# A change to a kernel

A Trainium2 kernel in raw Bass. Each change is traced through the code before it is run; then its result is given, and at the end why.

## The inputs

From the reference program:

~~~python
D_MODEL = 2048
BATCH = 1
SEQ = 256
DEPTH = 2
HEAD_DIM = 128
D_MIX = D_MODEL
N_HEADS_A = 10
N_HEADS_B = 6
N_HEADS_C = 8
N_HEADS_D = 8
IDX_HEADS = 16
IDX_DIM = 64
TOPK_MAX = 256
DILATED = ((128, 1), (512, 4), (2048, 16))
BLOCK = 128
ROPE_THETA = 10000.0
EPS = 1e-6
A_Q = N_HEADS_A * HEAD_DIM
IDX_Q = IDX_HEADS * IDX_DIM
B_W = N_HEADS_B * HEAD_DIM
C_W = N_HEADS_C * HEAD_DIM
D_W = N_HEADS_D * HEAD_DIM
SPLIT0 = (A_Q, HEAD_DIM, HEAD_DIM, IDX_Q, IDX_DIM, IDX_HEADS, B_W, B_W, B_W, D_MIX)
SPLIT1 = (C_W, C_W, C_W, D_W, D_W, D_W, N_HEADS_D, D_MIX)
IN0 = sum(SPLIT0)
IN1 = sum(SPLIT1)
F32 = jnp.float32
DEPTH_2 = 1
MIX_WIDTH = D_MODEL
NSA_HEADS = 8
NSA_KV_HEADS = 2
HEAD_DIM_2 = MIX_WIDTH // 2 // NSA_HEADS
NSA_WIDTH = NSA_HEADS * HEAD_DIM_2
GQA_GROUP = NSA_HEADS // NSA_KV_HEADS
KV_WIDTH = NSA_KV_HEADS * HEAD_DIM_2
ROPE_DIM = HEAD_DIM_2 // 4
ROPE_THETA_2 = 500000.0
CMP_LEN = 32
CMP_STRIDE = 16
CMP_HIDDEN = 2 * HEAD_DIM_2
SEL_LEN = 64
N_GATES = 3
def setup_inputs(seed=0):
    out = dict(first_inputs(seed))
    for name, value in second_inputs(seed + 1).items():
        if name != "x":
            out[name + "_2"] = value
    return out
def setup_inputs(seed=0):
    import zlib
    import numpy as np
    out = dict(_drawn_inputs(seed))
    spreads = {}
    factors = {'norm0': 3.512,
     'norm1': 4.839,
     'ff1_pre_g_2': 4.094,
     'ff1_post_g_2': 5.879,
     'mix_pre_g_2': 3.349,
     'mix_post_g_2': 13.265,
     'cmp_pos_k_2': 6.599,
     'nsa_gate_b_2': 46.309,
     'rg_b_a_2': 54.633,
     'rg_b_i_2': 40.988,
     'attn_out_g_2': 26.37,
     'rec_out_g_2': 26.669,
     'ff2_pre_g_2': 22.841,
     'ff2_post_g_2': 36.728,
     'ple_pre_g_2': 34.367,
     'ple_post_g_2': 25.248,
     'cmp_pos_v_2': 5.906,
     'conv_b_2': 4.946}
    for name, (base, spread) in spreads.items():
        noise = np.random.default_rng([zlib.crc32(name.encode()), seed]).standard_normal(out[name].shape)
        drawn = base * np.exp(spread * noise) if base else spread * noise
        out[name] = __import__('jax').numpy.asarray(drawn.astype(out[name].dtype))
    for name, factor in factors.items():
        out[name] = (out[name] * factor).astype(out[name].dtype)
    return out
~~~

## The kernel

This version passes the check below. Parts that the changes do not touch are left out, as marked.

~~~python
from contextlib import ExitStack
import numpy as np
import concourse.bass as bass
from concourse import mybir
F32 = mybir.dt.float32
F32R = mybir.dt.float32r
I32 = mybir.dt.int32
ACT = mybir.ActivationFunctionType
ALU = mybir.AluOpType
AX_X = mybir.AxisListType.X
P = 128
SEQ = 256
NT = SEQ // P
D = 2048
KC = D // P
BW = 512
# ... lines 17 to 19 left out
PARTS = 2
# ... lines 21 to 31 left out
QA, KA, VA, IQ, IK, IW, QB, KB, VB, G0 = 0, 1280, 1408, 1536, 2560, 2624, 2640, 3408, 4176, 4944
# ... lines 33 to 65 left out
def build(nc, t):
    blocks, units_of, block_of = [], {}, {}
    def plan(w, c0, widths, chunks=KC):
        first = len(blocks)
        for width in widths:
            in_turn([(w, c0, width, [(k, min(UC, chunks - k)) for k in range(0, chunks, UC)])])
            c0 += width
        return first
    def plan_other(units):
        return in_turn([(None, 0, 0, [None] * units)])
    def in_turn(several, turns=None):
        first = len(blocks)
        blocks.extend((None,) + b for b in several)
        if turns is None:
            turns = [n for n, b in enumerate(several) for _ in b[3]]
        for n in turns:
            b = first + n
            units_of.setdefault(b, []).append(len(block_of))
            block_of[len(block_of)] = (b, len(units_of[b]) - 1)
        for b in range(first, len(blocks)):
            blocks[b] = (units_of[b][0],) + blocks[b][1:]
        return first
    def out_blocks(w):
        k = [(c, UC) for c in range(0, KC, UC)]
        first = in_turn([(w, 0, BW, k), (w, BW, BW, k)], [0, 1] * 4)
# ... lines 91 to 101 left out
    def quarter(chunks):
        return [(k, UC) for k in chunks]
    MIX_COMPRESSED = plan(t["w_in_2"], ZKC, [BW])
    MIX_REC = plan(t["w_in_2"], ZG, [352])
    MIX_TOGETHER = in_turn([(t["w_in_2"], ZG + 352, 348, quarter(range(0, KC, UC))), (None, 0, 0, [None] * 4),
                            (t["w_in_2"], ZG + 700, 348, quarter(range(0, KC, UC))), (None, 0, 0, [None] * 4),
                            (t["w_in_2"], ZY, BW, quarter(range(0, KC, UC)))],
                           [0, 0, 1, 0, 1, 0, 1, 2, 1, 2, 2, 3, 2, 3, 4, 3, 4, 3, 4, 4])
    CMP = (MIX_TOGETHER + 1, MIX_TOGETHER + 3)
    MIX_Y = plan(t["w_in_2"], ZY + BW, [BW])
    MIX_Q = plan(t["w_in_2"], ZQ, [BW])
    MIX_WINDOW = plan(t["w_in_2"], ZKW, [BW])
    MIX_SELECTED = plan(t["w_in_2"], ZKS, [BW])
# ... lines 115 to 122 stand in the diff
    PLE_GATE = plan(t["w_ple_gate_2"], 0, [BW] * 4)
    PROJ_LAST = plan(t["w_ple_proj_2"], 3 * BW, [BW], 2)
    KEPT = {PROJ_AT_FF: 0, PROJ_AT_FF + 1: 1, PROJ_AT_MIX: 2}
    N_UNITS = len(block_of)
    first_unit = [b[0] for b in blocks]
# ... lines 128 to 135 left out
    for name, steps, normed in (("n0", 8, True), ("y0", 8, False), ("n1", 8, True), ("y1", 8, False),
# ... lines 137 to 141 left out
    with ExitStack() as ctx:
        def sb(name, shape, dt=F32):
            return ctx.enter_context(nc.sbuf_tensor(name, shape, dt))
        def sem(name):
            return ctx.enter_context(nc.semaphore(name))
        res = sb("res", [P, NT, D])
        with nc.sbuf_tensor("w_lo", [P, RAW, UNIT], F32R) as w_lo:
# ... lines 149 to 165 left out
        with nc.sbuf_tensor("work", [P, 4096], F32) as work:
            pass
        with nc.sbuf_tensor("value_parts", [P, 2, 1024], F32R) as value_parts:
# ... lines 169 to 171 left out
        h_hi = sb("h_hi", [P, UC, SEQ], F32R)
        h_lo = sb("h_lo", [P, UC, SEQ], F32R)
        with nc.sbuf_tensor("forget_rest", [P, NT, SEQ], F32) as forget_rest:
# ... lines 175 to 177 left out
        ps = ctx.enter_context(nc.psum_tensor("ps", [P, 8, BW], F32))
        z0 = z[:, 0:2 * W0].rearrange("p (t n) -> p t n", t=NT)
        z1 = z[:, 0:2 * W1].rearrange("p (t n) -> p t n", t=NT)
        z2 = z[:, 0:2 * W2].rearrange("p (t n) -> p t n", t=NT)
# ... lines 182 to 187 stand in the diff
        ple_gate = z[:, 6144:10240].rearrange("p (t n) -> p t n", t=NT)
        p_in = z[:, 11336:11848].rearrange("p (t n) -> p t n", t=NT)
        qkT = work[:, 0:1024].rearrange("p (b n) -> p b n", b=2)
        neg = work[:, 1024:1792].rearrange("p (b n) -> p b n", b=2)
        prob = work[:, 1792:2560].rearrange("p (b n) -> p b n", b=2)
        probT = work[:, 2560:2944]
        rest_a = work[:, 2944:3456]
        rest_b = work[:, 3456:3840]
        GAIN = {"n0": 0, "n1": 16, "ff1": 32, "mix": 48, "attn": 64, "rec": 72, "ff2": 80, "ple": 96}
# ... lines 197 to 203 left out
        last_weighted = [z[:, o:o + 2 * BW].rearrange("p (t n) -> p t n", t=NT) for o in (0, 1024, 10752, 14336)]
# ... lines 205 to 222 left out
        rg = work[:, 2048:4096].rearrange("p (m b j) -> p m b j", m=2, b=LB)
        by_block = lambda a: a.rearrange("p (b n) -> p b n", b=LB)
        o_attn = r2.rearrange("p (t n) -> p t n", t=NT)
        out_gain = z[:, W2 + ZX:W2 + ZX + D]
# ... lines 227 to 238 left out
        attn_rows = [scaled[:, 0], scaled[:, 1], work[:, 2048:2560], work[:, 2560:3072]]
# ... lines 240 to 243 left out
        cmp_padded = work[:, 3840:4096].rearrange("p (t h c) -> p t h c", t=NT, h=8)
        cmp_logits = work[:, 3456:3696]
        cmp_low = work[:, 3696:3712]
        cmp_sum = work[:, 3712:3728]
        x_landed = [sem(f"x_landed_{g}") for g in range(4)]
        const_landed = sem("const_landed")
        raw_landed = [sem(f"raw_landed_{j}") for j in range(RAW)]
        hi_ready = sem("hi_ready")
        parts_ready = sem("parts_ready")
        parts_used = sem("parts_used")
        drained = [sem("even_drained"), sem("odd_drained")]
        st_scaled, st_turned, st_gained, st_hi, st_done = (
            sem(n) for n in ("chunks_scaled", "chunks_turned", "chunks_gained", "chunks_hi", "chunks_done"))
        root_ready, rstd_ready = sem("root_ready"), sem("rstd_ready")
        act_chain, dve_chain = sem("act_chain"), sem("dve_chain")
        res_ready = sem("res_ready")
        gate_tanh = sem("gate_tanh")
        idx_turned, idx_copied, dots_ready, relu_ready, scored = (
            sem(n) for n in ("idx_turned", "idx_copied", "dots_ready", "relu_ready", "scored"))
        rotated = sem("rotated")
        qk_turned, qk_copied, logits_ready, negated, probs_ready, probs_turned, probs_copied, mixed, out_written = (
            sem(n) for n in ("qk_turned", "qk_copied", "logits_ready", "negated", "probs_ready", "probs_turned",
                             "probs_copied", "mixed", "out_written"))
        softplus_ready, arg_ready = sem("softplus_ready"), sem("arg_ready")
# ... lines 268 to 273 stand in the diff
            sem(n) for n in ("first_tile_done", "tail_added", "tail_squared", "tail_based", "tail_rooted"))
        ff_tanh, ff_silu, hid_ready, added = (sem(n) for n in ("ff_tanh", "ff_silu", "hid_ready", "added"))
        strict_landed, p_landed, mix_landed = sem("strict_landed"), sem("p_landed"), sem("mix_landed")
        cmp_landed = sem("cmp_landed")
        y_ready = sem("y_ready")
        grow_landed = sem("grow_landed")
        out_landed = sem("out_landed")
        block = ctx.enter_context(nc.Block())
        made = {n: sem(n) for n in (
# ... lines 283 to 291 left out
        for b in range(len(blocks)):
# ... lines 293 to 307 left out
            elif PLE_GATE <= b < PROJ_LAST:
                drain_kind[b] = "tanh"
        def place_of(b):
            _, _, c0, width, _ = blocks[b]
            if b < L0_OUT:
                return z0[:, :, c0:c0 + width]
            if L1_QKV <= b < L1_OUT:
                return z1[:, :, c0:c0 + width]
            if MIX_COMPRESSED <= b < OUT_PART:
                return z2[:, :, c0:c0 + width]
            if b in KEPT:
                return last_weighted[KEPT[b]]
            if MIX_OUT <= b < PROJ_AT_MIX or b == PROJ_LAST:
                return out2[:, :, c0:c0 + width]
            if b >= PLE_GATE:
                return ple_gate[:, :, c0:c0 + width]
            return res[:, :, c0:c0 + width]
# ... lines 325 to 364 left out
        for h in range(6):
            jobs.append((z0, QB + h * HD, KB + h * HD, VB + h * HD, "dilated"))
        for h in range(8):
            jobs.append((z1, QC + h * HD, KCC + h * HD, VC + h * HD, "stick"))
# ... lines 369 to 374 left out
        beside = [1, 0] * 8 + [3] + [4] * 3 + [3] * 3 + [4] + [2] * 6 + [3] + [1]
# ... lines 376 to 380 left out
        def lagging(advance):
            held = [0]
            def before(n, split=False):
                if beside[n]:
                    advance(held[0], split)
            def after(n, split=False):
                if beside[n]:
                    if split:
                        advance(1, True)
                    advance(beside[n] - 1 - split)
                else:
                    advance(held[0])
                held[0] = 1 if beside[n] else 0
            def flush():
                advance(held[0])
# ... lines 396 to 398 left out
        def _(sp):
            def load(u, j, dst, src, first=False):
                if not first:
                    sp.wait_ge(parts_used, u - (RAW - 1))
                sp.dma_start(dst, src).then_inc(raw_landed[j], 16)
            def slot(j, chunks, width):
                return raw[:, j, :].rearrange("p (k n) -> p k n", k=UC)[:, 0:chunks, 0:width]
            def load_block(b):
                u, w, c0, width, units = blocks[b]
                for g, (k0, n) in enumerate(units):
                    if b == L0_QKV:
                        if g == 0:
                            sp.dma_start(ident[:], t["ident"]).then_inc(ident_landed, 16)
                        c = slice(g * BW, (g + 1) * BW)
                        sp.dma_start(res[:, :, c], t["x"][:, :, c]).then_inc(x_landed[g], 16)
                        if g == 0:
                            sp.dma_start(cols[:], t["cols"]).then_inc(cols_landed, 16)
                            for k in range(UC):
                                sp.dma_start(slot(0, UC, width)[:, k], w[k * P:(k + 1) * P, c0:c0 + width]).then_inc(
# ... lines 418 to 420 left out
                    load(u + g, j, slot(j, n, width),
                         w[k0 * P:(k0 + n) * P, c0:c0 + width].rearrange("(k p) n -> p k n", p=P), u < RAW)
            def load_units(u0, u1):
                for u in range(u0, u1):
                    b, place = block_of[u]
                    _, w, c0, width, units = blocks[b]
                    j = u % RAW
                    if b in CMP:
                        w1 = t[("cmp_k_w1", "cmp_v_w1")[CMP.index(b)]]
                        load(u, j, raw[:, j, :].rearrange("p (l n) -> p l n", l=8),
                             w1[place * 1024:(place + 1) * 1024, :].rearrange("(l p) n -> p l n", p=P))
                    else:
                        k0, n = units[place]
                        load(u, j, slot(j, n, width),
                             w[k0 * P:(k0 + n) * P, c0:c0 + width].rearrange("(k p) n -> p k n", p=P))
            def load_run(b, count):
                u, w, c0, width, units = blocks[b]
                def body(n, i, r):
                    for j, (k0, m) in enumerate(units):
                        load(n * 4 + (u + j), j, slot(j, m, width),
                             w[k0 * P:(k0 + m) * P, bass.ds(n * BW + c0, BW)].rearrange("(k p) n -> p k n", p=P))
                each(sp, count, body)
            def load_ff(b, gate, up, down, then):
# ... lines 444 to 455 left out
                with sp.Fori(0, FB - 1) as i:
# ... lines 457 to 459 left out
            def load_gain(row):
                sp.dma_start(grow, t["rows"][row:row + 1, :].to_broadcast([P, D])).then_inc(grow_landed, 16)
# ... lines 462 to 466 left out
            load_units(first_unit[L0_OUT], end_unit[L0_OUT + 3])
            sp.wait_ge(group_gated, 4)
            sp.dma_start(other_mask[:], t["strict"]).then_inc(strict_landed, 16)
# ... lines 470 to 474 left out
            load_units(first_unit[L1_OUT], first_unit[L1_OUT + 2])
            sp.wait_ge(group_gated, 8)
            load_gain(0)
            load_units(first_unit[L1_OUT + 2], end_unit[L1_OUT + 3])
            def ff1_gain():
                sp.wait_ge(res_gained, 4)
                load_gain(1)
            load_ff(FF1, t["ff1_w_gate"], t["ff1_w_up"], t["ff1_w_down"], ff1_gain)
            load_units(first_unit[MIX_COMPRESSED], first_unit[MIX_Y])
            sp.wait_ge(parts_used, end_unit[CMP[0]])
            for m, name in enumerate(("rg_w_a", "rg_w_i")):
                sp.dma_start(rg[:, m], t[name].rearrange("b i j -> i b j")).then_inc(mix_landed, 16)
            load_units(first_unit[MIX_Y], first_unit[MIX_Q])
            for m, name in enumerate(("cmp_k_w2", "cmp_v_w2")):
                sp.dma_start(cmp_w2[:, m], t[name].rearrange("(k p) n -> p k n", p=P)).then_inc(cmp_landed, 16)
            load_units(first_unit[MIX_Q], first_unit[OUT_PART])
            sp.wait_ge(made["rec_out_squared"], 1)
            sp.dma_start(out_gain, t["rows"][2:3, :].to_broadcast([P, D])).then_inc(grow_landed, 16)
            load_units(first_unit[OUT_PART], first_unit[MIX_OUT] + 4)
            sp.wait_ge(made["rec_lo"], 1)
            sp.dma_start(p_in, t["p"]).then_inc(p_landed, 16)
            load_units(first_unit[MIX_OUT] + 4, first_unit[FF2])
            def ff2_gain():
# ... lines 498 to 507 stand in the diff
                sp.wait_ge(res_updated, 24 + 4 + g + 1)
                c = slice(g * BW, (g + 1) * BW)
                sp.dma_start(t["out"][:, 1, c], res[:, 1, c]).then_inc(out_landed, 16)
            sp.wait_ge(out_landed, 80)
# ... lines 512 to 515 left out
        def _(pool):
# ... lines 517 to 524 left out
                pool.dma_start(shape, t[name]).then_inc(const_landed, 16)
            pool.dma_start(forget_b, t["b_f1"].to_broadcast([P, 8])).then_inc(const_landed, 16)
            pool.dma_start(gate_bias, t["nsa_gate_b"].to_broadcast([P, 24])).then_inc(const_landed, 16)
            pool.wait_ge(group_gated, 8)
# ... lines 529 to 534 stand in the diff
            at = [0]
            def unit(u, j, k0, n, width, bank, first, last, x=(x_hi, x_lo), half=None, low=None):
                hi = w_hi[:, j, :].rearrange("p (k n) -> p k n", k=UC)
                lo = w_lo[:, j, :].rearrange("p (k n) -> p k n", k=UC)
# ... lines 539 to 583 left out
            def advance(n, x=(x_hi, x_lo), low=None):
                for _ in range(n):
                    u = at[0]
                    b, place = block_of[u]
                    _, _, _, width, units = blocks[b]
                    if place == 0 and drains_before[b]:
                        pe.wait_ge(drained[pair_of[b]], drains_before[b])
                    unit(u, u % RAW, *units[place], width, 2 * pair_of[b], place == 0, place == len(units) - 1, x,
                         low=low)
                    at[0] += 1
            def advance_half(half):
                u = at[0]
                b, place = block_of[u]
                _, _, _, width, units = blocks[b]
                if half == 0 and place == 0 and drains_before[b]:
                    pe.wait_ge(drained[pair_of[b]], drains_before[b])
                unit(u, u % RAW, *units[place], width, 2 * pair_of[b], place == 0, place == len(units) - 1, half=half)
                at[0] += half
# ... lines 602 to 686 left out
            def turn_qk(n):
# ... lines 688 to 690 left out
                for m, c0 in enumerate((q,) if keys_kept(n) else (q, k)):
                    for tt in range(NT):
                        i = nc.tensor.transpose(ps[:, 7, (2 * m + tt) * P:(2 * m + tt + 1) * P],
                                                zz[:, tt, c0:c0 + HD], ident[:])
# ... lines 695 to 735 left out
            def turn_y(layer, g):
                zz, c0 = ((z0, G0), (z1, G1))[layer]
# ... lines 738 to 750 left out
                for tt in range(NT):
                    for c in range(UC):
                        k = c0 + (g * UC + c) * P
# ... lines 754 to 756 left out
            def next_y(layer):
                place = block_of[at[0]][1]
                s = turned_before[f"y{layer}"] + 2 * (place + 1)
                pe.wait_ge(st_hi if place else st_done, s)
                advance(1, low=lambda: pe.wait_ge(st_done, s))
            halves = [0]
            def advance_halves(count):
                for _ in range(count):
                    if at[0] == first_unit[OUT_PART]:
                        pe.wait_ge(made["rec_lo"], 1)
                    advance_half(halves[0] % 2)
# ... lines 768 to 785 left out
            def mixer_heads():
# ... lines 787 to 789 left out
                for n in range(32, 48):
                    if n + 1 < 48:
                        if n + 1 in (36, 40):
                            pe.wait_ge(rotated, 6 if n + 1 == 36 else 7)
# ... lines 794 to 808 left out
            def heads(n0, n1):
                for n in range(n0, n1):
                    if n + 1 < n1:
                        if n + 1 == 24:
                            all_drained(pe, L1_REST + 4)
                        turn_qk(n + 1)
                    if n == 11:
# ... lines 816 to 831 stand in the diff
                layer = n1 // 16 - 1
                turn_y(layer, 1)
                next_y(layer)
                mix(n1 - 1)
                next_y(layer)
                turn_y(layer, 2)
                next_y(layer)
                turn_y(layer, 3)
                while at[0] < first_unit[OUT_OF[layer] + 2]:
                    next_y(layer)
# ... lines 842 to 849 stand in the diff
                for tt in range(NT):
                    i = nc.tensor.transpose(ps[:, 7, tt * P:(tt + 1) * P],
                                            z0[:, tt, IQ + p * P:IQ + (p + 1) * P], ident[:])
                if p == 0:
# ... lines 854 to 860 stand in the diff
                pe.wait_ge(idx_copied, p + 1)
                for h in (2 * p, 2 * p + 1):
                    if h >= 2:
# ... lines 864 to 872 left out
            pe.wait_ge(rotated, 2)
# ... lines 874 to 877 left out
            pe.wait_ge(rotated, 3)
# ... lines 879 to 982 left out
            def turn_channels(c0):
                for b in range(LB):
                    for tt in range(NT):
                        i = nc.tensor.transpose(ps[:, 4 + b // 2, (b % 2) * SEQ + tt * P:(b % 2) * SEQ + (tt + 1) * P],
                                                z2[:, tt, c0 + b * P:c0 + (b + 1) * P], ident[:])
# ... lines 988 to 995 left out
            pe.wait_ge(rotated, 4)
            for m, c0 in enumerate((ZKC, ZVC)):
                for g in range(2):
                    for tt in range(NT):
                        i = nc.tensor.transpose(ps[:, 4 + m, g * SEQ + tt * P:g * SEQ + (tt + 1) * P],
                                                z2[:, tt, c0 + g * HD:c0 + (g + 1) * HD], ident[:])
# ... lines 1002 to 1042 left out
            pe.wait_ge(rotated, 5)
# ... lines 1044 to 1094 left out
        def _(act):
# ... lines 1096 to 1100 left out
            def link(ins):
                chain[0] += 1
                ins.then_inc(act_chain, 1)
                act.wait_ge(act_chain, chain[0])
# ... lines 1105 to 1115 left out
            def split_next(u):
                if u < N_UNITS:
                    split_hi(u, u % RAW)
# ... lines 1119 to 1198 left out
            def advance(n, held=False):
                for _ in range(n):
                    u = at[0]
                    if not held:
                        split_next(u + PARTS)
                    b, place = block_of[u]
                    if place == len(blocks[b][4]) - 1:
                        drain(b)
                    at[0] += 1
            def until(u):
                advance(u - at[0])
            def run(b, count, zz, c0):
                u = first_unit[b]
                def body(n, i, r):
# ... lines 1213 to 1215 left out
                    for tt in range(NT):
                        k = nc.scalar.activation(zz[:, tt, bass.ds(n * BW + c0, BW)], ps[:, 2 * pair + tt, :],
# ... lines 1218 to 1221 left out
            def rms(src, n):
                for tt in range(NT):
                    link(nc.scalar.activation(work[:, 0:n], src(tt), ACT.Square, accum_out=ssq[:, tt:tt + 1]))
# ... lines 1225 to 1227 left out
            def res_norm(ready=None):
                def norm(g):
# ... lines 1230 to 1232 left out
                    if g == 3:
                        mean_of(next_ssq, 1.0 / D, EPS, root)
# ... lines 1235 to 1251 left out
            def first_block(name, gain=True, norm=None, held=False):
                if held:
                    split_next(at[0] + 1)
                if name == "n0":
                    first_hi(0, 1)
                hi_group(name, 0, gain)
                if name == "n0":
                    first_hi(1, UC)
                for g in range(4):
                    if g < 3:
                        hi_group(name, g + 1, gain)
                    if name == "n0" and g == 0:
# ... lines 1264 to 1267 left out
            def tiled_first_block(name, norm, others=()):
                hi_tile(name, 0)
                if others:
                    split_next(at[0] + PARTS)
# ... lines 1272 to 1344 left out
            def heads(n0, n1):
                held, rest, flush = lagging(advance)
                for n in range(n0, n1):
# ... lines 1348 to 1351 left out
                    if n == 17:
                        split_next(at[0] + PARTS)
                        split_next(at[0] + PARTS + 1)
                        held(n, True)
                    elif beside[n] >= 2:
                        held(n)
                    if jobs[n][4] == "stick":
# ... lines 1359 to 1364 left out
                    if beside[n] < 2:
                        held(n)
# ... lines 1367 to 1376 left out
            def mixer_heads():
                split_at = (32, 33, 35, 37, 39, 41, 43, 45, 46)
                u = first_unit[MIX_Q2] + PARTS
                copy_qk(32)
                for n in range(32, 48):
# ... lines 1382 to 1397 left out
                    if n in split_at:
                        split_next(u)
# ... lines 1400 to 1402 left out
                at[0] = u - PARTS
            def y_hi(layer, g):
                for tt in range(NT):
                    s = 2 * g + tt
                    act.wait_ge(st_turned, turned_before[f"y{layer}"] + s + 1)
                    nc.scalar.activation(x_hi[:, g * UC:(g + 1) * UC, tt * P:(tt + 1) * P],
                                         ps[:, y_bank(layer, s), :].rearrange("p (k n) -> p k n", k=UC),
# ... lines 1410 to 1416 stand in the diff
                    act.wait_ge(dots_ready, 2 * p - 2)
# ... lines 1418 to 1424 stand in the diff
                for h in (2 * p, 2 * p + 1):
                    act.wait_ge(dots_ready, h + 1)
                    if h >= 2:
# ... lines 1428 to 1455 left out
            def last_norm_and_ff1(g):
                mean_of(post_ssq, 1.0 / D, EPS, root)
                mean_of(next_ssq, 1.0 / D, 0.0, next_mean)
# ... lines 1459 to 1465 left out
            def feed_forward(b, no, hname):
# ... lines 1467 to 1500 left out
                split_next(u + 13)
                split_next(at[0] - 2)
                for j in range(3):
                    if j < 2:
                        split_next(at[0] - 1 + j)
                    act.wait_ge(added, added_before(no) + 4 * (FB - 1) + j + 1)
                    tail_sums([out2[:, tt, j * BW:(j + 1) * BW] for tt in range(NT)], j, 2.0)
                for tt in range(NT):
                    act.wait_ge(tail_added, 2 * no + tt + 1)
                    tail_root_of(tt, out2[:, tt, 3 * BW:4 * BW], 2.0)
                    if tt == 0:
                        split_next(at[0] + 1)
# ... lines 1513 to 1534 left out
            nc.scalar.activation(work[:, 0:2048].rearrange("p (b n) -> p b n", b=LB), four(),
# ... lines 1536 to 1551 left out
            for k in range(2):
                i = nc.scalar.activation(
                    cmp_hidT_heads[:, k, :].rearrange("p (g h c) -> p g h c", g=2, h=4),
                    ps[:, 6, 64 + 32 * k:96 + 32 * k].rearrange("p (g c) -> p g c", g=2).unsqueeze(2).to_broadcast(
# ... lines 1556 to 1606 left out
            split_next(at[0] + PARTS)
# ... lines 1608 to 1614 left out
            tiled_first_block("ple", updated_norm(2), (PROJ_AT_FF, PROJ_AT_FF + 1))
            advance(11)
            act.wait_ge(made["ple_gated"], 3)
            tail_sums([out2[:, tt, 2 * BW:3 * BW] for tt in range(NT)], 2)
            b = PLE_GATE + 3
            for tt in range(NT):
# ... lines 1621 to 1625 left out
                nc.scalar.activation(place_of(b)[:, tt], summed(b)[:, tt], ACT.Tanh,
# ... lines 1627 to 1629 left out
                tail_root_of(tt, place_of(PROJ_LAST)[:, tt])
        @block.vector
        def _(dve):
# ... lines 1633 to 1637 left out
            def link(ins):
                chain[0] += 1
                ins.then_inc(dve_chain, 1)
                dve.wait_ge(dve_chain, chain[0])
# ... lines 1642 to 1656 left out
            def drain(b):
                kind = drain_kind[b]
                done = lambda: dve.wait_ge(parts_used, end_unit[b])
                if kind == "residual":
                    done()
                    V.scalar_tensor_tensor(place_of(b), summed(b), 0.5, place_of(b), ALU.mult,
                                           ALU.add).then_inc(drained[pair_of[b]], 1)
                elif kind == "output":
                    done()
                    dve.wait_ge(grow_landed, 48)
# ... lines 1667 to 1670 left out
                    V.tensor_tensor(place_of(b), out_part if j == 2 else summed(b), gain_row(j, out_gain),
                                    ALU.mult).then_inc(drained[pair_of[b]], 1)
                elif kind == "gate":
                    skip = 8 if b == L1_FORGET else 0
                    dve.wait_ge(gate_tanh, gate_no[b])
                    V.scalar_tensor_tensor(place_of(b)[:, :, skip:], place_of(b)[:, :, skip:], 1.0,
                                           summed(b)[:, :, skip:], ALU.add, ALU.mult).then_inc(drained[pair_of[b]], 1)
                elif kind == "tanh" and b < PLE_GATE + 3:
                    dve.wait_ge(drained[pair_of[b]], drains_before[b] + 1)
                    j = b - PLE_GATE
                    c = slice(j * BW, (j + 1) * BW)
# ... lines 1682 to 1689 stand in the diff
                if u < N_UNITS:
                    split_lo(u, u % RAW)
            def advance(n, held=False):
                for _ in range(n):
                    u = at[0]
                    if not held:
                        split_next(u + PARTS)
                    b, place = block_of[u]
                    if place == len(blocks[b][4]) - 1:
                        drain(b)
                    at[0] += 1
# ... lines 1701 to 1724 left out
            def lo_group(name, g, gain=True, between=None):
                banks = [ps[:, 6 + tt, :].rearrange("p (k n) -> p k n", k=UC) for tt in range(NT)]
                if gain:
                    for tt in range(NT):
# ... lines 1729 to 1732 left out
                        V.tensor_tensor(gained[:, tt], banks[tt], column.unsqueeze(2).to_broadcast([P, UC, P]),
# ... lines 1734 to 1741 left out
            def first_block(name, gain=True, norm=None, held=False, update=None):
# ... lines 1743 to 1746 left out
                lo_group(name, 0, gain, (lambda: first_lo(0, 1)) if name == "n0" else ahead(1))
                if held:
                    split_next(at[0] + 1)
                if name == "n0":
                    first_lo(1, UC)
                for g in range(4):
# ... lines 1753 to 1756 left out
                    if name == "n0" and g == 0:
                        split_lo(1, 1)
                    advance(1)
            def gain_tile(name, g, tt):
# ... lines 1761 to 1765 left out
                V.tensor_tensor(gained[:, tt], ps[:, turn_bank(s), :].rearrange("p (k n) -> p k n", k=UC),
                                column.unsqueeze(2).to_broadcast([P, UC, P]), ALU.mult).then_inc(st_gained, 1)
# ... lines 1768 to 1820 left out
            def rotate(zz, tt, c0, n, step, half, cos, sin, last=None):
                v = zz[:, tt, c0:c0 + n * step].rearrange("p (h e) -> p h e", h=n)[:, :, 0:2 * half]
# ... lines 1823 to 1825 left out
                both = lambda tab: tab.unsqueeze(1).unsqueeze(1).to_broadcast([P, n, 2, half])
# ... lines 1827 to 1839 left out
            def negate(n):
                kind = jobs[n][4]
                dve.wait_ge(logits_ready, n + 1)
                if n >= 2:
                    dve.wait_ge(probs_ready, n - 1)
                mask = {"sparse": rest_a[:, 0:384], "dilated": other_mask[:]}.get(kind, causal[:])
                if kind == "window":
                    h = mixer_head(n)
                    V.tensor_copy(cmp_logits[:, 30 * h:30 * h + 30].rearrange("p (t c) -> p t c", t=NT),
                                  ps[:, 4, 384:416].rearrange("p (t c) -> p t c", t=NT)[:, :, 0:NCMP])
                link(V.scalar_tensor_tensor(neg[:, n % 2, :], ps[:, 4, 0:384], -SCALE, mask, ALU.mult, ALU.add))
                for tt in range(NT):
                    i = V.tensor_reduce(low[:, n % 2, tt:tt + 1], neg[:, n % 2, keys_of[tt]], AX_X, ALU.min)
                i.then_inc(negated, 1)
            def stick_logits(n):
# ... lines 1855 to 1869 left out
            def ones_row(n):
                return ones[:, 0:1].to_broadcast([P, n])
            def write_out(n):
                zz, q, _, _, kind = jobs[n]
                dve.wait_ge(mixed, n + 1)
                o = ps[:, 6, 0:2 * HD].rearrange("p (t d) -> p t d", t=NT)
                if kind == "stick":
                    V.tensor_copy(zz[:, :, q:q + HD], o).then_inc(out_written, 1)
                    return
                link(V.reciprocal(inv, total[:, n % 2, :]))
                if kind in ("selected", "window"):
                    h = mixer_head(n)
                    c = 3 * h + (1 if kind == "selected" else 2)
                    link(V.tensor_tensor(share, inv, nsa_gates[:, :, c], ALU.mult))
                for tt in range(NT):
                    if kind in ("selected", "window"):
                        dst = o_attn[:, tt, h * HD:(h + 1) * HD]
                        if kind == "window":
                            i = V.tensor_scalar(dst, o[:, tt, :], share[:, tt:tt + 1], None, ALU.mult)
                        else:
                            i = V.scalar_tensor_tensor(dst, o[:, tt, :], share[:, tt:tt + 1], dst, ALU.mult, ALU.add)
                        if n == 47 and tt == 0:
                            i.then_inc(made["attn_left"], 1)
                    else:
                        i = V.tensor_scalar(zz[:, tt, q:q + HD], o[:, tt, :], inv[:, tt:tt + 1], None, ALU.mult)
                i.then_inc(out_written, 1)
            def forget_sums():
                dve.wait_ge(gate_tanh, gate_no[L1_FORGET])
                b = forget_b.unsqueeze(1).to_broadcast([P, NT, 8])
# ... lines 1899 to 1904 left out
            def heads(n0, n1):
                held, rest, flush = lagging(advance)
                for n in range(n0, n1):
                    if n == 18:
                        forget_sums()
                    elif n == 20:
                        forget_logs()
# ... lines 1912 to 1941 stand in the diff
                    advance(1)
                y_lo(layer, 1)
                if layer:
# ... lines 1945 to 1947 left out
                write_out(n1 - 1)
                advance(1)
                gate_heads(layer, 3)
                y_lo(layer, 2)
                advance(1)
                y_lo(layer, 3)
                advance(first_unit[OUT_OF[layer] + 2] - at[0])
            def beside_first_head(n):
                if n % 2 == 0:
                    if n:
                        split_next(at[0] + PARTS)
# ... lines 1959 to 1965 left out
                elif n == 13:
                    y_lo(0, 0)
# ... lines 1968 to 1972 left out
            def mixer_heads():
                split_at = (33, 35, 36, 39, 40, 42, 46)
                u = first_unit[MIX_Q2] + PARTS
                for n in range(32, 48):
                    if n > 32:
                        copy_probs(n - 1)
                    negate(n)
                    if n in split_at:
                        split_next(u)
# ... lines 1982 to 2001 left out
                    if n > 32:
                        write_out(n - 1)
                copy_probs(47)
                split_next(u)
                dve.wait_ge(made["attn_squared"], 2)
                V.tensor_scalar(attn_base, attn_ssq[:, :, 0], EPS, None, ALU.add).then_inc(made["attn_based"], 1)
                write_out(47)
                at[0] = u + 1 - PARTS
# ... lines 2010 to 2015 left out
            def turn_heads(c0, k, done):
                for tt in range(NT):
                    rotate(z2, tt, c0, k, HD, 16, turn_tab[:, 0, tt, :], turn_tab[:, 1, tt, :],
                           rotated if done and tt == NT - 1 else None)
            def compressed_logits():
# ... lines 2021 to 2024 left out
                V.tensor_tensor(cl, cl, cmp_low.unsqueeze(2).to_broadcast([P, 16, NCMP]),
                                ALU.subtract).then_inc(made["cmp_negated"], 1)
            def compressed_probs():
# ... lines 2028 to 2035 left out
                V.tensor_tensor(cmp_padded[:, :, :, 0:NCMP].rearrange("p t h c -> p h t c"),
                                cmp_p.rearrange("p (h t c) -> p h t c", h=8, t=NT),
                                cs.unsqueeze(3).to_broadcast([P, 8, NT, NCMP]),
# ... lines 2039 to 2059 left out
            def y_lo(layer, g):
                for tt in range(NT):
                    s = 2 * g + tt
                    dve.wait_ge(st_hi, turned_before[f"y{layer}"] + s + 1)
                    c = (slice(None), slice(g * UC, (g + 1) * UC), slice(tt * P, (tt + 1) * P))
                    V.tensor_tensor(x_lo[c], ps[:, y_bank(layer, s), :].rearrange("p (k n) -> p k n", k=UC),
                                    x_hi[c].bitcast(F32), ALU.subtract).then_inc(st_done, 1)
            dve.wait_ge(cols_landed, 16)
            first_block("n0", norm=reciprocal_root)
# ... lines 2069 to 2072 left out
            for c0, k in ((IQ, 12), (IQ + 12 * 64, 5)):
                for tt in range(NT):
                    rotate(z0, tt, c0, k, 64, 32, rope64[:, 0, tt, :], rope64[:, 1, tt, :])
                    if c0 == IQ or tt == 0:
# ... lines 2077 to 2080 left out
            i.then_inc(rotated, 1)
# ... lines 2082 to 2110 left out
            for c0, k in ((QA, 6), (QA + 6 * HD, 5), (QB, 6), (KB, 6)):
                if c0 == QB:
                    dve.wait_ge(rotated, 2)
                    all_drained(dve, L0_GATE)
# ... lines 2115 to 2121 stand in the diff
            V.tensor_scalar(half_ba, cols[:, BA:BA + 8], 0.5, None, ALU.mult)
            V.tensor_scalar(half_bi, cols[:, BI:BI + 8], 0.5, None, ALU.mult)
            link(V.tensor_copy(pos_f, position[:]))
            for tt in range(NT):
# ... lines 2126 to 2155 left out
            def last_gain(j):
                dve.wait_ge(grow_landed, 16)
                dve.wait_ge(first_squared, j + 1)
                columns = res[:, :, j * BW:(j + 1) * BW]
                V.tensor_tensor(columns, columns, gain_row(j), ALU.mult).then_inc(res_gained, 1)
# ... lines 2161 to 2181 left out
            def feed_forward(b, no, hname):
# ... lines 2183 to 2200 left out
                def down_added(u, i, j):
                    dve.wait_ge(parts_used, u + (j + 1))
                    bank = 4 + 2 * (j % 2)
                    o = out2[:, :, j * BW:(j + 1) * BW]
# ... lines 2205 to 2214 left out
                def weighted(j, tiles=range(NT)):
                    for tt in tiles:
                        c = slice(j * BW, (j + 1) * BW)
                        i = V.tensor_tensor(ff_weighted[:, tt, c], out2[:, tt, c], grow[:, c], ALU.mult)
# ... lines 2219 to 2228 left out
                for j in range(4):
                    split_next(u + 10 + j)
# ... lines 2231 to 2234 left out
                dve.wait_ge(grow_landed, 32 * (no + 1))
                split_next(at[0] - 2)
                for j in range(3):
                    down_added(u, FB - 1, j)
                    if j < 2:
                        split_next(at[0] - 1 + j)
# ... lines 2241 to 2243 left out
                def last(tt):
# ... lines 2245 to 2248 left out
                    o = out2[:, tt, 3 * BW:4 * BW]
# ... lines 2250 to 2255 left out
                def third():
                    dve.wait_ge(tail_added, 2 * no + 2)
                    weighted(3).then_inc(grow_used, 1)
                    dve.wait_ge(grow_used, no + 1)
# ... lines 2260 to 2263 left out
            def first_parts():
                split_next(at[0] + 1)
# ... lines 2266 to 2276 left out
            for m, pos in enumerate((POSK, POSV)):
                dve.wait_ge(made["cmp_turned"], m + 1)
                x = cmp_x[m].rearrange("p (l g c) -> p l g c", l=32, g=2)
                for g in range(2):
                    for half in range(2):
                        src = ps[:, 4 + m, g * SEQ:(g + 1) * SEQ].rearrange("p (c l) -> p l c", l=16)
                        i = V.tensor_tensor(
                            x[:, 16 * half:16 * half + 16, g, 0:NCMP], src[:, :, half:half + NCMP],
                            cols[:, pos + 16 * half:pos + 16 * half + 16].unsqueeze(2).to_broadcast([P, 16, NCMP]),
# ... lines 2286 to 2293 left out
            bias = gate_bias.unsqueeze(1).to_broadcast([P, NT, 24])
# ... lines 2295 to 2336 left out
            link(V.tensor_tensor(r1, r0, work[:, 0:2048], ALU.mult))
# ... lines 2338 to 2341 left out
            V.tensor_tensor(cmp_vs.rearrange("p (h n) -> p h n", h=8),
                            ps[:, 7, P:2 * P].unsqueeze(1).to_broadcast([P, 8, P]),
                            cmp_diag.unsqueeze(2).to_broadcast([P, 8, P]), ALU.mult).then_inc(made["cmp_kv_ready"], 1)
# ... lines 2345 to 2358 left out
            def attention_gain(s):
# ... lines 2360 to 2364 left out
                V.tensor_tensor(gained[:, tt], ps[:, attn_bank(s), :].rearrange("p (k n) -> p k n", k=UC),
                                column.unsqueeze(2).to_broadcast([P, UC, P]), ALU.mult).then_inc(st_gained, 1)
# ... lines 2367 to 2380 left out
            split_next(at[0] + PARTS)
            at[0] += 1
            def last_outputs(tt):
                b = MIX_OUT + 3
                i = V.tensor_tensor(place_of(b)[:, tt], summed(b)[:, tt], out_gain[:, 3 * BW:4 * BW], ALU.mult)
# ... lines 2386 to 2397 left out
            tiled_first_block("ff2", add_output(lambda g: out2[:, :, g * BW:(g + 1) * BW]), reciprocal_root,
                              first_outputs, (nothing, second_outputs, another, nothing, nothing))
            last, second_tile, third = feed_forward(FF2, 1, "h2")
            def second_projection():
                split_next(at[0] + 1)
# ... lines 2403 to 2408 left out
            update = add_output(lambda g: last_weighted[g])
            for tt in range(NT):
                if tt == 0:
                    dve.wait_ge(first_tile_done, 4)
                else:
                    dve.wait_ge(parts_used, first_unit[b] + 1)
                dve.wait_ge(made["last_gate_tanh"], tt + 1)
# ... lines 2416 to 2422 stand in the diff
_WEIGHTS = {"w_in0": "w_in0", "w_out0": "w_out0", "w_in1": "w_in1", "w_out1": "w_out1", "w_in_2": "w_in_2",
            "w_out_2": "w_out_2", "w_ple_gate_2": "w_ple_gate_2", "w_ple_proj_2": "w_ple_proj_2",
            "ff1_w_gate": "ff1_w_gate_2", "ff1_w_up": "ff1_w_up_2", "ff1_w_down": "ff1_w_down_2",
# ... lines 2426 to 2428 left out
def kernel(**inputs):
# ... lines 2430 to 2439 left out
    arrays["x"] = g["x"].reshape(SEQ, D)
    arrays["p"] = g["p_2"].reshape(SEQ, -1)
    arrays["positions"] = g["positions_2"].reshape(NT, P).T.astype(np.int32)
    arrays["rows"] = np.stack([g["norm_f"], g["ff1_post_g_2"][0], g["mix_post_g_2"][0], g["ff2_post_g_2"][0],
# ... lines 2444 to 2458 left out
    t["out"] = nc.dram_tensor("result", (SEQ, D), F32, kind="ExternalOutput").ap()
# ... lines 2460 to 2463 left out
    return r.results[0]["result"].reshape(1, SEQ, D)
~~~

## The check

Each version is built for the chip and then run in the instruction-level simulator with its race detector on. The run must end, and the outputs must be finite and agree with the reference within bounds. A version can fail by a data race, a semaphore race, a deadlock, NaN or inf, wrong values, a read of memory that it has not written, or a refusal by the build. The simulator fills memory that was never written with NaN and refuses most reads of bytes that still belong to an earlier tile. The race detector takes semaphore waits and drains, with what follows from them, as order. Queue order serves between TensorE's matmuls and transposes, except in the row-tile case below; on another engine it does not order a compute instruction's write after an earlier compute instruction's read, whatever the distance. It also counts as data races, when nothing orders them, two engines on one PSUM bank and 32-partition quadrant, reads included; two matmuls from different row tiles of one tiling mode into one bank and quadrant; and two Pool instructions in which different Q7 cores both read or both write the same 16 partitions, the cores being counted from each operand's start partition. A wait on an engine's compute instruction covers its earlier compute instructions. Most reads of SBUF or PSUM bytes last written under another tensor's name are refused, padding included.

## Change 1, to the kernel above

~~~diff
--- before.py
+++ after.py
@@ -115,8 +115,9 @@
     MIX_Q2 = in_turn([(t["w_in_2"], ZQ + BW, BW, quarter((8, 12, 0, 4)))])
     OUT_PART = in_turn([(t["w_out_2"], 2 * BW, BW, quarter((8, 12)))])
     MIX_OUT = in_turn([(t["w_out_2"], c * BW, BW, quarter((8, 12, 0, 4))) for c in range(2)], [0, 0, 1, 1, 0, 0, 1, 1])
-    in_turn([(t["w_out_2"], 2 * BW, BW, [(k, 2) for k in (0, 2, 4, 6)])])
-    in_turn([(t["w_out_2"], 3 * BW, BW, [(8, 2), (10, 2)] + quarter((12, 0, 4)))])
+    in_turn([(t["w_out_2"], 2 * BW, BW, [(k, 2) for k in (0, 2, 4, 6)]),
+             (t["w_out_2"], 3 * BW, BW, quarter((12, 0)) + [(8, 2), (10, 2)] + quarter((4,)))],
+            [0, 0, 1, 0, 0, 1, 1, 1, 1])
     PROJ_AT_MIX = plan(t["w_ple_proj_2"], 2 * BW, [BW], 2)
     FF2 = plan_other(12 * FB)
     PROJ_AT_FF = plan(t["w_ple_proj_2"], 0, [BW] * 2, 2)
@@ -182,6 +183,7 @@
         rot_a, rot_b = z[:, 13984:14752], z[:, 14752:15520]
         ik_twice = z[:, 15520:15776].rearrange("p (t n) -> p t n", t=NT)
         grow = z[:, 12288:14336]
+        ple_gain = work[:, 2048:4096]
         out2 = z[:, 2048:6144].rearrange("p (t n) -> p t n", t=NT)
         silu = z[:, 0:1024].rearrange("p (t n) -> p t n", t=NT)
         hid = z[:, 1024:2048].rearrange("p (t n) -> p t n", t=NT)
@@ -268,6 +270,7 @@
         ident_landed, cols_landed, group_gated = sem("ident_landed"), sem("cols_landed"), sem("group_gated")
         first_parts_landed = [sem(f"first_part_landed_{k}") for k in range(UC - 1)]
         first_hi_ready, first_lo_ready = sem("first_hi_ready"), sem("first_lo_ready")
+        ple_gain_landed = sem("ple_gain_landed")
         grow_used, res_updated, res_gained, first_squared = (
             sem(n) for n in ("grow_used", "res_updated", "res_gained", "first_squared"))
         first_tile_done, tail_added, tail_squared, tail_based, tail_rooted = (
@@ -498,10 +501,7 @@
                 all_drained(sp, FF2)
                 load_gain(3)
             load_ff(FF2, t["ff2_w_gate"], t["ff2_w_up"], t["ff2_w_down"], ff2_gain)
-            load_units(first_unit[PROJ_AT_FF], first_unit[PLE_GATE + 1])
-            sp.wait_ge(grow_used, 2)
-            load_gain(4)
-            load_units(first_unit[PLE_GATE + 1], N_UNITS)
+            load_units(first_unit[PROJ_AT_FF], N_UNITS)
             sp.wait_ge(res_updated, 24 + 4)
             sp.dma_start(t["out"][:, 0, :], res[:, 0, :]).then_inc(out_landed, 16)
             for g in range(4):
@@ -529,6 +529,7 @@
             nc.gpsimd.memset(out2, 0.0).then_inc(added, 1)
             pool.wait_ge(res_updated, 16)
             nc.gpsimd.memset(out2, 0.0).then_inc(added, 1)
+            pool.dma_start(ple_gain, t["rows"][4:5, :].to_broadcast([P, D])).then_inc(ple_gain_landed, 16)
         ALL_CONST = 16 * (len(CONSTANTS) + 2)
         @block.tensor
         def _(pe):
@@ -816,16 +817,17 @@
                         turn_y(0, 0)
                     if n < 16:
                         advance_half(n % 2)
+                    elif n < 31:
+                        advance(1)
+                    else:
+                        next_y(1)
                     if n > n0:
                         mix(n - 1)
                     if n == 30:
-                        advance(1)
                         turn_y(1, 0)
                         advance(2)
-                    elif n == 31:
-                        next_y(1)
-                    elif n >= 16:
-                        advance(beside[n])
+                    elif 16 <= n < 31:
+                        advance(beside[n] - 1)
                     if n + 1 < n1:
                         logits(n + 1)
                     turn_probs(n)
@@ -842,8 +844,7 @@
             pe.wait_ge(ident_landed, 16)
             first_block("n0", of_res, lambda s: pe.wait_ge(x_landed[s // 2], 16), next_in_plan)
             advance(20)
-            advance(4)
-            pe.wait_ge(rotated, 1)
+            advance(3)
             def turn_idx(p):
                 if p:
                     pe.wait_ge(idx_copied, p)
@@ -854,7 +855,10 @@
                     for tt in range(NT):
                         i = nc.tensor.transpose(ps[:, 7, (2 + tt) * P:(3 + tt) * P], ik_twice[:, tt, :], ident[:])
                 i.then_inc(idx_turned, 1)
+            advance_half(0)
+            pe.wait_ge(rotated, 1)
             turn_idx(0)
+            advance_half(1)
             for p in range(8):
                 if p < 7:
                     turn_idx(p + 1)
@@ -1410,7 +1414,7 @@
                                          ACT.Copy).then_inc(st_hi, 1)
             first_block("n0", norm=res_norm(lambda g: act.wait_ge(x_landed[g], 16)))
             advance(20)
-            advance(4)
+            advance(3)
             def copy_idx(p):
                 act.wait_ge(idx_turned, p + 1)
                 if p >= 2:
@@ -1418,7 +1422,9 @@
                 if p == 0:
                     nc.scalar.activation(probT[:, 0:SEQ], ps[:, 7, SEQ:2 * SEQ], ACT.Copy)
                 nc.scalar.activation(qkT[:, p % 2, 0:SEQ], ps[:, 7, 0:SEQ], ACT.Copy).then_inc(idx_copied, 1)
+            split_next(at[0] + PARTS)
             copy_idx(0)
+            advance(1, held=True)
             for p in range(8):
                 if p < 7:
                     copy_idx(p + 1)
@@ -1682,8 +1688,8 @@
                     V.scalar_tensor_tensor(out2[:, :, c], place_of(b), 1.0, last_weighted[j], ALU.add,
                                            ALU.mult).then_inc(made["ple_gated"], 1)
                     dve.wait_ge(made["ple_gated"], j + 1)
-                    dve.wait_ge(grow_landed, 80)
-                    V.tensor_tensor(last_weighted[j], out2[:, :, c], gain_row(j), ALU.mult)
+                    dve.wait_ge(ple_gain_landed, 16)
+                    V.tensor_tensor(last_weighted[j], out2[:, :, c], gain_row(j, ple_gain), ALU.mult)
             def gain_row(j, row=grow):
                 return row[:, j * BW:(j + 1) * BW].unsqueeze(1).to_broadcast([P, NT, BW])
             def split_next(u):
@@ -1912,30 +1918,28 @@
                     if n > n0:
                         copy_probs(n - 1)
                     stick = jobs[n][4] == "stick"
-                    (stick_logits if stick else negate)(n)
+                    if n:
+                        (stick_logits if stick else negate)(n)
                     if n < 16:
                         beside_first_head(n)
                         if n > n0:
                             write_out(n - 1)
                         continue
-                    if n == 31:
-                        y_lo(1, 0)
-                    if not stick:
-                        held(n)
-                    if n > n0:
-                        write_out(n - 1)
                     if n == 17:
                         split_next(at[0] + PARTS)
                         split_next(at[0] + PARTS + 1)
+                    held(n, n == 17)
                     if stick:
-                        held(n, n == 17)
                         stick_sums(n)
+                    if n > n0:
+                        write_out(n - 1)
                     if n < n1 - 1:
                         rest(n, n == 17)
                     if n == 28:
                         gate_heads(1, 0)
                     elif n == 30:
                         gate_heads(1, 1)
+                        y_lo(1, 0)
                 copy_probs(n1 - 1)
                 layer = n1 // 16 - 1
                 if layer == 0:
@@ -2115,7 +2119,12 @@
                 for tt in range(NT):
                     rotate(z0, tt, c0, k, HD, 64, rope128[:, 0, tt, :], rope128[:, 1, tt, :],
                            rotated if c0 in (QA + 6 * HD, KB) and tt == NT - 1 else None)
-                    advance(1)
+                    if c0 == KB and tt == NT - 1:
+                        split_next(at[0] + PARTS)
+                        negate(0)
+                        advance(1, held=True)
+                    else:
+                        advance(1)
             heads(0, 16)
             advance(4)
             last_and_first_block("n1", reciprocal_root)
@@ -2416,7 +2425,7 @@
                 V.scalar_tensor_tensor(place_of(b)[:, tt], ple_gate[:, tt, 3 * BW:4 * BW], 1.0, summed(b)[:, tt],
                                        ALU.add, ALU.mult).then_inc(tail_added, 1)
                 dve.wait_ge(tail_added, 4 + tt + 1)
-                link(V.tensor_tensor(last_weighted[3][:, tt], place_of(b)[:, tt], grow[:, 3 * BW:4 * BW], ALU.mult))
+                link(V.tensor_tensor(last_weighted[3][:, tt], place_of(b)[:, tt], ple_gain[:, 3 * BW:4 * BW], ALU.mult))
                 tail_rstd(tt)
                 for g in range(4):
                     update(g, tt)
~~~

### Trace

**Step 1. The hunks.**
1. Plan: blocks MIX_OUT+2 and MIX_OUT+3 become one interleaved `in_turn` over 9 units. The chunk order of +3 changes.
2. New view `ple_gain = work[:, 2048:4096]`.
3. New semaphore `ple_gain_landed`.
4. SP: `wait_ge(grow_used, 2)` and `load_gain(4)` go.
5. Pool: a DMA of rows 4:5 into `ple_gain`, after the second memset of `out2`.
6. PE heads: for n from 16 to 30 one unit moves before `mix(n-1)`; `next_y(1)` moves before `mix(30)`.
7. PE index start: `advance(3)`, half a unit, wait `rotated` 1, `turn_idx(0)`, the other half (bank 7).
8. ACT: `advance(3)`, a split, `copy_idx(0)`, then one held advance.
9. DVE drain "tanh": waits `ple_gain_landed`, reads `ple_gain`.
10. DVE heads: `negate(0)` leaves the loop; `held` precedes `write_out`; `y_lo(1, 0)` moves to the end of n=30.
11. DVE rotations: `negate(0)` before the last advance.
12. DVE tail: reads `ple_gain[:, 3*BW:4*BW]`.

**Step 2. Unit plan.** `quarter((12, 0))` gives (12,4),(0,4), so +3 has (12,4),(0,4),(8,2),(10,2),(4,4), which covers chunks 0 to 15 once. +2 has (0,2),(2,2),(4,2),(6,2), chunks 0 to 7, and OUT_PART supplies 8 to 15. The turns hold four 0s and five 1s, so nine units as before. Load and matmul read the same `units[place]`, and `first` and `last` go by place, so the sums stay complete.

Are all x chunks ready? MIX_OUT already used 8, 12, 0 and 4 for both of its blocks in the eight units before. Unit (12,4) of +3 reads chunks that both of those blocks have consumed by then.

Bank reuse: +3 now opens at the third unit and PE waits for `drained[pair]`. MIX_OUT+1 ends with unit 8 of its own run, three units earlier. DVE splits u+2 before that drain, so the waited-for drain does not need the blocked unit. The assignment in `pair_of` is left out. Two interleaved neighbours are already used by MIX_OUT and MIX_OUT+1, and `drain` of +2 now falls at the fifth unit. The hidden tiled tail begins with a unit of +3, still (4,4) last. Nothing printed contradicts this.

**Step 3. Gain row, counts.** The `grow_landed` counts were 16 (row 0), 32 (row 1), 48 (`out_gain`), 64 (row 3) and 80 (row 4). Printed waits are 16, 48 and `32 * (no + 1)` = 32 or 64, and the only 80 is replaced. Removing the last load strands no printed wait. The removed `grow_used` wait guarded the overwrite of `grow` by row 4, and that overwrite is gone too. DVE still waits on `grow_used` itself.

**Step 4. Gain row, landing.** Does the DMA land over live bytes? Pool issues it behind its `wait_ge(res_updated, 16)`. The final waits are 24+4 and up to 24+8, so 24 updates precede the last tiled update; tiled updates add 8, so 16 means that the mixer output is in the residual. Users of work 2048:4096 named in print are `rg`, `attn_rows[2:4]`, `prob`, `probT`, `rest_a`, `rest_b` and the `cmp_*` views, all mixer or earlier. `attn_rows` reach the residual through transposes, `st_gained` and MIX_OUT, so their reads precede update 16.

After that, `rms` would write `work[:, 0:n]`, n at most 2048 for D, but no printed line calls it. The scratch of `tail_sums` and the placement of `scaled` and `gained` are left out, so that exclusion is not fully printed. The bytes are written and read under the name `work`.

The DMA is SBUF-side 128 partitions of 2048 contiguous fp32 with no cast, which is legal from Pool. It increments its own semaphore by 16, the full count that the Trainium skill's DMA page requires for landed data. DVE waits 16 in the drain of PLE_GATE, before the tail read, and the tail is later on the same engine behind that wait.

**Step 5. Index start.** PE has run 4+20+3 = 27 units. `advance_half(0)` does half of unit 27 with `at[0] += 0`, then waits `rotated` 1. Could DVE need all of unit 27 before that increment? Its loop condition `c0 == IQ or tt == 0` holds for three of four trips, which points to units 24, 25 and 26 processed there. Processing 26 splits 28, which needs parts slot 28 % 4 = 0, used last by unit 24. PE completed it. The bodies of those lines are left out, but this count does not need unit 27 used.

ACT then splits unit 29, which needs unit 25 used. PE reaches half 1 right after `turn_idx(0)`, with no wait on `idx_copied`. `copy_idx(0)` follows, and `turn_idx(1)` waits `idx_copied` 1. No cycle. The held advance skips its own split, so unit 29 is split once.

**Step 6. `negate(0)`.** DVE splits `at[0] + PARTS`, negates, then advances held. `if n:` stops the second run, so `negated` still rises once for head 0. It waits `logits_ready` 1. `rotated` reaches 2 at QA+6*HD, before this point, so PE can turn head 0. Splits for the next units are already issued, and only one drain is held back. A four-unit block of the other pair lies between that drain and its next user. The link's chain count rises in order.

**Step 7. Heads 16 to 31, PE against DVE.** Let S be the units through beside[n-1]. For n=17, S=3: PE runs unit 3 before `mix(16)`. Its DVE split was made on processing unit 1, in `rest(16)`, which advances 2. DVE at 17 splits two explicitly, then `held` handles unit 2 with `split=True`, matching the ACT form `held(n, True)`. `write_out(16)` then waits `mixed` 17, which PE reaches after unit 3. Then `rest` goes on.

For a middle trip, n=25: PE's first unit was split by `rest(24)` (beside 2, so advance 1, which reaches one past `held`). Unit S's split is made when S-2 is processed, and `held(24)` plus `rest(24)` cover it. `write_out(24)` after `held(25)` needs only that unit and `mix(24)`.

PE sums: 1 + (beside-1) for n<30, and 1+2 at n=30. Totals are unchanged. Bank 6 is guarded by `mixed` and `out_written`, and both keep their order per head.

**Step 8. `y_lo(1, 0)`.** PE at n=30 runs one unit, `mix(29)`, `turn_y(1, 0)`, two units. DVE: `write_out(29)`, `rest(30)` of two units, `gate_heads(1, 1)`, then `y_lo`, which waits `st_hi`. `rest(30)` needs neither PE's first unit of this trip nor the next, and none of these wait for `st_done`.

PE's `next_y(1)` at n=31 waits `st_done`, now supplied before `negate(31)`. DVE's `held(31)` follows. x_lo chunks 0 to 3 are last read by the unit before the final three, so the write does not meet a reader.

Is ACT's `y_hi(1, 0)` issued before its wait for `negated` of head 31? Those ACT lines are left out. If it came after, DVE and ACT would wait on each other; the printed lines do not show that.

**Step 9. Weighing.** No printed line yields a failure. The riskiest new access is the Pool DMA into work 2048:4096, closed on the writing side by `pool.wait_ge(res_updated, 16)` and on the reading side by `dve.wait_ge(ple_gain_landed, 16)`. What remains open is hidden scratch in `work`, and after it the place of ACT's `y_hi(1, 0)`, which would give a deadlock. The forecast is a pass with moderate confidence.

Verdict before the run: it passes the check (chance of passing: 71 in 100).

### Result

The version failed with a data race.

~~~text
RaceCondition: Single-core race (core 0)
WRITE(h_hi) without proper synchronization with prior op WRITE(work) that updates ple_gain_landed to 16, but this WRITE only waited on ple_gain_landed >= 0. The prior op is SDMA packets on SWDGE queue 0 (qPoolDynamic) engines 0,1,2,3,4,5,6,7,8,9,10,11,12,13,14,15 (#9 on engine 0).
Prior Instruction I-908 :  PL DMACopy out=[dt.float32@work_set+2048:[[4096, 128], [1, 2048]]] in=[dt.float32@in_rows_set+8192:[[0, 128], [1, 2048]]] queue=qPoolDynamic mode=Copy oob_is_err=True cce_op=AluOpType.bypass single_packet=False ant_dge_precooked=False  update:S[ple_gain_landed]+=16
Current Instruction I-12238 : ACT Activation wait:S[chunks_turned]>=R[Activation_tmp_12235] out=[dt.float32r@h_hi_set:[[1024, 128], [256, 4], [1, 128]]] in=[dt.float32@ps_set+3072:[[4096, 128], [1, 512]], 0, 1, 0] func=ActivationFunctionType.Copy  update:S[chunks_hi]++1
~~~

## Trying a fix

ACT instruction I-12238 writes `h_hi` where Pool's DMA I-908 has written `work` from element 2048, having waited for `ple_gain_landed` only to 0. The printed `with` for `work` closes on `pass`, so its bytes are released before `h_hi` and `h_lo` are allocated. If they likely follow the 2048 elements of `value_parts`, their 1024 elements each cover `work[:, 2048:4096]`. Change 1 issues the DMA at `res_updated` 16, before FF2 fills and reads those parts. An ACT wait for the landing would only let FF2 destroy the row. The DMA can instead follow FF2's last matmul. Units are numbered consecutively, so `parts_used` at `first_unit[PROJ_AT_FF]` counts every FF2 unit. Waiting on Pool keeps the separate buffer and SP's unbroken loads; the other readers already wait for the landing.

~~~diff
--- before.py
+++ after.py
@@ -530,4 +530,5 @@
             pool.wait_ge(res_updated, 16)
             nc.gpsimd.memset(out2, 0.0).then_inc(added, 1)
+            pool.wait_ge(parts_used, first_unit[PROJ_AT_FF])
             pool.dma_start(ple_gain, t["rows"][4:5, :].to_broadcast([P, D])).then_inc(ple_gain_landed, 16)
         ALL_CONST = 16 * (len(CONSTANTS) + 2)
~~~

The wait orders the DMA after all FF2 matmuls and, through PE's waits, after the writes of both parts. No later `h_hi` or `h_lo` write is printed. Pool's `added` increments precede the wait, so FF2 can finish. The first run raised no race for tile 1 of `ff2` against the early DMA, which suggests that norm scratch avoids this half. Hidden scratch special to the `ple` tail remains the main risk; a pass is likely. Chance of passing: 85 in 100.

The patched version passed the check.

The run confirms that ordering the DMA after FF2's matmuls cures the fault; the patched version was not run on a chip. It does not prove the guessed placement after `value_parts`, nor which scratch the left-out lines use. It gives up the row's load during FF2, so part of the prefetch, but keeps the separate buffer and SP's unbroken loads. FF2's lines that fill and read `h_hi` and `h_lo` are left out; the message names only one ACT write to `h_hi`.

## Why change 1 failed

The rule that decides the case is in the check's text: only waits, drains and what follows from them order two engines' accesses to the same bytes, whatever names the tensors carry. `ple_gain_landed` orders the row's readers on DVE after the DMA, but orders nothing against FF2's writers and readers of the hidden parts.

Before the change these lines were protected by their place and by a wait. Row 4 went into `grow`, in `z`, behind `sp.wait_ge(grow_used, 2)`.

A chip would be harmed: the DMA can land on live hidden values, and FF2's later writes to `h_hi` destroy gain values before PLE reads them (not run). The Trainium skill's DMA page adds that only the full semaphore count means that the data has landed, but even that count does not keep the bytes intact afterwards.

The trace in hindsight. Step 4 went wrong. It asked whether the DMA lands over live bytes, but looked only for users under the name `work` and for the hidden scratch of `tail_sums`, `scaled` and `gained`, and said "The bytes are written and read under the name `work`". It took the tensor to own its range alone, although its printed context closes on `pass` and other tensors are allocated after it. The row had to survive FF2, where the hidden parts are needed, so this was the first thing to test.

Step 9 ranked the right access as riskiest and then closed it with two waits, neither of which orders the DMA against the later `h_hi` writes. Its open risk, "hidden scratch in `work`", looked for the wrong kind of user. The other doubt, a deadlock around `y_hi(1, 0)`, did not come true: the patched version keeps those lines and passes.

To carry over. When a load is moved, or is given bytes of a reused scratch tensor, check from the allocation contexts and sizes which other tensors hold the same bytes. Every access to those bytes under those names must be ordered either before the load or no earlier than the last read of what it loaded.
